# A change to a kernel

A Trainium2 kernel in raw Bass. Each change is traced through the code before it is run; then its result is given, and at the end why.

## The inputs

From the reference program:

~~~python
D_MODEL = 1024
BATCH = 1
SEQ = 256
DEPTH = 1
D_POOL = D_MODEL // 2
POOL_WINDOWS = (2, 4, 8, 16)
N_POOL_GROUPS = len(POOL_WINDOWS)
POOL_GROUP_DIM = D_POOL // N_POOL_GROUPS
V_HEAD_DIM = 64
N_HEADS = (D_MODEL // 2) // V_HEAD_DIM
D_ATTN = N_HEADS * V_HEAD_DIM
D_MIX = D_POOL + D_ATTN
QK_NOPE_DIM = 64
QK_ROPE_DIM = 32
QK_DIM = QK_NOPE_DIM + QK_ROPE_DIM
Q_LORA_RANK = D_MODEL // 4
KV_LORA_RANK = D_MODEL // 8
ROPE_THETA = 10000.0
Q_BLOCK = 128
D_IN_PROJ = D_POOL + Q_LORA_RANK + KV_LORA_RANK + QK_ROPE_DIM
N_EXPERTS = 32
TOP_K = 4
D_EXPERT = D_MODEL
SWIGLU_ALPHA = 1.702
SWIGLU_LIMIT = 7.0
MOE_BLOCK = 128
RMS_EPS = 1e-6
HEAD_DIM = 64
N_HEADS_2 = D_MODEL // HEAD_DIM
ML_HEADS = N_HEADS_2 // 4
FOX_HEADS = (N_HEADS_2 - ML_HEADS) // 2
MOBA_HEADS = N_HEADS_2 - ML_HEADS - FOX_HEADS
FOX_W = FOX_HEADS * HEAD_DIM
ML_W = ML_HEADS * HEAD_DIM
MOBA_W = MOBA_HEADS * HEAD_DIM
ML_CHUNK = 64
ML_CONV = 4
MOBA_BLOCK = 256
MOBA_TOPK = 3
ALIBI_MAX = 8.0
def setup_inputs(seed=0):
    out = dict(first_inputs(seed))
    for name, value in second_inputs(seed + 1).items():
        if name != "x":
            out[name + "_2"] = value
    return out
def setup_inputs(seed=0):
    import zlib
    import numpy as np
    out = dict(_drawn_inputs(seed))
    spreads = {}
    factors = {'b_gate_up': 8.0,
     'b_down': 8.0,
     'b_ada_2': 5.238,
     'norm1_g_2': 8.0,
     'norm2_g_2': 8.0,
     'fox_f_bias_2': 8.0,
     'fox_q_g_2': 8.0,
     'fox_k_g_2': 8.0,
     'ml_conv_b_2': 64.0,
     'ml_i_bias_2': 64.0,
     'ml_f_bias_2': 8.0,
     'ml_h_g_2': 53.041,
     'moba_q_g_2': 8.0,
     'moba_k_g_2': 8.0}
    for name, (base, spread) in spreads.items():
        noise = np.random.default_rng([zlib.crc32(name.encode()), seed]).standard_normal(out[name].shape)
        drawn = base * np.exp(spread * noise) if base else spread * noise
        out[name] = __import__('jax').numpy.asarray(drawn.astype(out[name].dtype))
    for name, factor in factors.items():
        out[name] = (out[name] * factor).astype(out[name].dtype)
    return out
~~~

## The kernel

This version passes the check below. Parts that the changes do not touch are left out, as marked.

~~~python
from contextlib import ExitStack
import concourse.bass as bass
from concourse import mybir
F32 = mybir.dt.float32
BF16 = mybir.dt.bfloat16
I32 = mybir.dt.int32
ALU = mybir.AluOpType
ACT = mybir.ActivationFunctionType
AX = mybir.AxisListType
P = 128
D = 1024
T = 256
NT = T // P
KD = D // P
EPS = 1e-6
# ... lines 16 to 19 left out
RSQRT_SCALE = -2.0 ** -13
# ... lines 21 to 25 left out
Q_LORA, KV_LORA, ROPE, NOPE, VDIM, HEADS = 256, 128, 32, 64, 64, 8
# ... lines 27 to 29 left out
EXPERTS, TOPK, FE = 32, 4, 1024
# ... lines 31 to 34 left out
HD = 64
# ... lines 36 to 43 left out
SLOTS, SLOT = 12, 2048
# ... lines 45 to 63 left out
N_IN1 = ADA_FIRST
N_QB = N_IN1 + len(IN1_CHUNKS) + ADA_NEXT - ADA_FIRST
N_KVB = N_QB + 1
# ... lines 67 to 73 stand in the diff
N_DN2 = N_GU2 + 2 * PAIRS
N_END = N_DN2 + FT // 2
def ada_at(i):
# ... lines 77 to 82 left out
def slot_of(n):
    return (n if n < N_MOE else n - LEAD) % SLOTS
def expert_slot(e, i):
    return (N_MOE + i - (0 if isinstance(e, int) and e == 0 else LEAD)) % SLOTS
# ... lines 87 to 102 left out
VEC_ROWS = {}
# ... lines 104 to 112 left out
CONST = {}
# ... lines 114 to 116 left out
for _name, _n in (("ident", P), ("ones", P), ("tri_inc", P), ("tri_exc", P), ("mask", P), ("iota", PASSES * P),
                  ("slope", NT * MOBA), ("bias_row", 16), ("inv", HALF), ("pass_expert", 96), ("pass_block", 96), ("pass_floor", 96),
                  ("pass_rank", 16), ("pick", EXPERTS + 1)):
    CONST[_name] = (_at, _n)
# ... lines 121 to 131 stand in the diff
out_half x_added scores_done rowmax_ready probs_ready smat_ready probs_turned pt_kept pv_done o_free att_rows att_turned att_cols
pool_steps up_steps o_up_steps o_steps parts_done parts_kept logits_done shifted exp_ready routed ranks_done
lists_ready bias_split
# ... lines 135 to 138 left out
moe_done x_summed x_squared z_ready ff_ready ff_ln decay_ready cum_done cum_kept cumt_turned bias_rows conv_in conv_turned
conv_sum conv_tanh conv_silu qk_sq w_scaled heads_ready heads_turned heads_cols ml_exp ml_m ml_guard ml_tanh
bcast_done bcast_kept y_turned y_kept gate_used silu_ready h_ready out_ready out_stored""".split()
class Steps:
    def __init__(self, eng, own, signals):
        self.eng, self.own, self.signals, self.n, self.told = eng, own, signals, 0, {}
    def step(self, ins):
        self.n += 1
        ins.then_inc(self.own, 1)
        self.eng.wait_ge(self.own, self.n)
    def tell(self, ins, name):
        self.told[name] = self.told.get(name, 0) + 1
        ins.then_inc(self.signals[name], 1)
        self.eng.wait_ge(self.signals[name], self.told[name])
def two_blocks(nc, ins, consts, band, out):
    with ExitStack() as ctx:
        def sb(name, shape, dt=F32):
            return ctx.enter_context(nc.sbuf_tensor(name, shape, dt))
        def sem(name):
            return ctx.enter_context(nc.semaphore(name))
        ring = sb("ring", [P, SLOTS, SLOT])
        x_sb = sb("x_sb", [P, NT, D])
        rows = sb("rows", [P, NT, D])
# ... lines 162 to 169 stand in the diff
        gate_b = sb("gate_b", [P, D])
# ... lines 171 to 177 stand in the diff
        c_rep = sb("c_rep", [P, KD, 32])
        wide = sb("wide", [P, 1036])
        router = sb("router", [P, KD, EXPERTS])
        wpool = sb("wpool", [P, GROUPS, P])
        maskb = sb("maskb", [P, P], BF16)
        rowb = sb("rowb", [P, 16], BF16)
        identb = sb("identb", [P, P], BF16)
        ms = sb("ms", [P, NSTAT])
        rs = sb("rs", [P, NSTAT])
        rsqrt_tmp = sb("rsqrt_tmp", [P, 48])
        rmax = sb("rmax", [P, 16, NT])
        nmax = sb("nmax", [P, 16, NT])
        psum_row = sb("psum_row", [P, 16, NT])
        rank = sb("rank", [P, NT, EXPERTS + 1])
        gates = sb("gates", [P, NT, EXPERTS + 1])
        pos_i = sb("pos_i", [P, NT], I32)
        lists = sb("lists", [1, 36], I32)
# ... lines 195 to 198 left out
        PS = ctx.enter_context(nc.psum_tensor("PS", [P, 8, 512], F32))
        sig = {name: sem(name) for name in SIGNALS}
# ... lines 201 to 203 left out
        def const(name, parts=P):
            a, n = CONST[name]
            return cst[0:parts, a:a + n]
        def col(name, i=0):
            return vcol[:, VEC_ROWS[name][0] + i:VEC_ROWS[name][0] + i + 1]
        def stat(tile, request):
            return tile[:, STAT_AT[request]:STAT_AT[request] + STAT_W[request]]
        ident, ones = const("ident"), const("ones")
# ... lines 212 to 224 left out
        rope_tmp = [rope_area[:, i * 256:(i + 1) * 256].rearrange("p (t h n) -> p t h n", t=NT, h=HEADS)
                    for i in range(4)]
        ang, turns = (rope_area[:, a:a + NT * HALF].rearrange("p (t n) -> p t n", t=NT) for a in (0, NT * HALF))
        att = rows[:, :, 0:512]
# ... lines 229 to 238 left out
        top = work[:, 6480:6496].rearrange("p (t e) -> p t e", t=NT)
        logit_parts = work[:, 7000:7000 + T]
        chosen = work[:, 6496:6560].rearrange("p (t e) -> p t e", t=NT)
# ... lines 242 to 253 stand in the diff
        proj = work[:, 0:NT * IN2].rearrange("p (t n) -> p t n", t=NT)
        tail = work[:, NT * IN2:7488]
# ... lines 256 to 263 left out
        sq_buf = [rows[:, 0, 0:768], rows[:, 1, 0:768], gfin[:, 0:768], wide[:, 0:768]]
# ... lines 265 to 273 left out
        def bank(b):
            return PS[:, b, :]
# ... lines 276 to 338 left out
        ATT_SCALE = {1: float(QK) ** -0.5, 2: float(HD) ** -0.5}
        block = ctx.enter_context(nc.Block())
        @block.sync
        def _(sp):
            def load(n):
                src, k, w = chunk_source(n)
# ... lines 345 to 347 left out
                sp.dma_start(dst, src).then_inc(landed[slot_of(n)], 16)
            def load_small(dst, src, name, **kw):
                sp.dma_start(dst, src, **kw).then_inc(sig[name], 16)
            def load_vec(name):
                at, n = VEC_ROWS[name]
# ... lines 353 to 359 left out
            for n in range(SLOTS):
                load(n)
                if n == 2:
                    load_small(cst[:, CONST_FIRST:NCONST], consts[:, CONST_FIRST:NCONST], "const2_in")
                    load_small(pos_i[:, :], ins["positions"][0].rearrange("(t p) -> p t", p=P), "pos_in",
                          allow_slow_non_contiguous=True)
                if n == 3:
                    for i in range(3):
                        load_small(bgu_f[32 * i:32 * i + 32, :], ins["b_gate_up"][0], "bgu_in")
                if n == 5:
                    load_small(band_sb, band, "band_in")
                if n == 7:
                    load_small(wpool[:, :, :], ins["w_pool"][0].rearrange("g c d -> c g d"), "wpool_in")
                if n == 8:
                    for j in range(4):
# ... lines 375 to 381 stand in the diff
                    continue
                if name in ("fox_q_g_2", "fox_k_g_2", "moba_q_g_2", "moba_k_g_2"):
                    load_small(vec[at:at + 1, 0:HD], src, "vec2_in")
                    load_small(vec[at:at + 1, HD:P], src, "vec2_in")
                elif name == "ml_conv_w_2":
                    load_small(vec[at:at + n, :], src[0].rearrange("j (c p) -> (j c) p", p=P), "vec2_in")
                else:
                    load_small(vec[at:at + n, :], src.rearrange("o (k p) -> (o k) p", p=P), "vec2_in")
            for n in range(SLOTS, N_MOE):
                load(n)
                if n == SLOTS:
                    for i in range(3):
                        load_small(bdown_f[32 * i:32 * i + 32, :], ins["b_down"][0], "bdown_in")
                if n == SLOTS + 2:
                    load_small(router[:, :, :].rearrange("p (j k) e -> p j (k e)", k=2), ins["w_router"][0].rearrange("(j p k) e -> p j (k e)", p=P, k=2), "router_in")
                    load_small(brouter[:, :], ins["b_router"][0].partition_broadcast(P), "brouter_in")
                if n == N_OUT1:
                    load_small(gfin[:, :], ins["g_final"].partition_broadcast(P), "gfin_in")
                    load_small(bias14[:, 0:6], ins["fox_f_bias_2"][0].partition_broadcast(P), "bias14_in")
                    load_small(bias14[:, 6:10], ins["ml_f_bias_2"][0].partition_broadcast(P), "bias14_in")
                    load_small(bias14[:, 10:14], ins["ml_i_bias_2"][0].partition_broadcast(P), "bias14_in")
# ... lines 403 to 406 left out
            def load_lead(dst, lo, wait, n):
                sp.wait_ge(sig[wait], n)
                row = gu_dram[4 + lo // (2 * SLOT), :, lo % (2 * SLOT):][:, 0:dst.shape[1]]
                sp.dma_start(dst, row).then_inc(sig["lead_in"], 16)
# ... lines 411 to 419 stand in the diff
                load_pair(2, c, N_MOE + SLOTS + c + 2 - (LEAD if c < LEAD else 0))
            with sp.Fori(3, EXPERTS) as e:
# ... lines 422 to 438 left out
        def _(pe):
# ... lines 440 to 454 left out
            pe.wait_ge(sig["const_in"], 16)
            pe.wait_ge(sig["vec_in"], 2 * 16)
            pe.wait_ge(sig["vec_a_in"], (len(VEC_FIRST) - 2) * 16)
            pe.transpose(bank(6)[:, 0:NVEC_FIRST], vec[0:NVEC_FIRST, :],
                         ident[0:NVEC_FIRST, 0:NVEC_FIRST]).then_inc(sig["vec_turned"], 1)
# ... lines 460 to 514 left out
            pe.wait_ge(sig["band_in"], 16)
# ... lines 516 to 532 left out
            pe.wait_ge(sig["wpool_in"], 16)
# ... lines 534 to 541 left out
            pe.wait_ge(sig["vec2_in"], VEC_DMAS * 16)
# ... lines 543 to 577 left out
            def attention_1(extra):
                heads = list(attention_heads(1))
                for i in range(HEADS + 2):
# ... lines 581 to 595 left out
                    if i >= 2:
# ... lines 597 to 602 left out
                        mm.then_inc(sig["pv_done"], 1)
# ... lines 604 to 656 left out
            pe.wait_ge(sig["router_in"], 16)
# ... lines 658 to 665 left out
            for t in range(NT):
                mm = pe.matmul(bank(5)[:, t * EXPERTS:(t + 1) * EXPERTS], logit_parts[:, t * P:(t + 1) * P],
                               const("pick")[:, 0:EXPERTS], start=True, stop=True)
            mm.then_inc(sig["logits_done"], 1)
            pe.wait_ge(sig["routed"], 1)
            pe.matmul(bank(5)[:, 0:32], const("tri_exc"), chosen[:, 0, :], start=True, stop=True)
            pe.matmul(bank(5)[:, 32:64], ones, chosen[:, 0, :], start=True, stop=False)
            pe.matmul(bank(5)[:, 32:64], const("tri_exc"), chosen[:, 1, :], start=False, stop=True)
            pe.matmul(bank(5)[:, 64:96], ones, chosen[:, 0, :], start=True, stop=False)
# ... lines 675 to 683 stand in the diff
                    for t in range(NT):
                        mm = pe.matmul(bank(2)[:, k * CAP:(k + 1) * CAP], rows[:, t, k * P:(k + 1) * P],
# ... lines 686 to 688 left out
            def moe_gate_up(weights, used):
                for b in range(2):
                    for h in range(2):
                        pe.matmul(bank(b)[CAP * h:CAP * (h + 1), :], sel_b[:, :],
                                  bias_b[:, b * FE + h * 512:b * FE + (h + 1) * 512], start=True, stop=False)
# ... lines 694 to 703 stand in the diff
                    mm = pe.transpose(bank(3)[:, t * P:(t + 1) * P], sel_s[:, t, :], ident)
                mm.then_inc(done, 1)
            def moe_turn_act(done):
                for j in range(4):
                    mm = pe.transpose(bank(0)[:, j * P:(j + 1) * P],
                                      act_buf.rearrange("p (q k) -> p q k", k=4)[:, :, j], ident)
                mm.then_inc(done, 1)
            def moe_down(weights, used):
# ... lines 712 to 714 left out
                for s in range(4):
                    w = weights(s)
                    for f in (2 * s, 2 * s + 1):
                        lhs = act_t[:, (f % 4) * P + CAP * (f // 4):][:, 0:CAP]
                        for h in range(2):
                            mm = pe.matmul(bank(3)[CAP * h:CAP * (h + 1), :], lhs,
                                           w[:, (f % 2) * D + h * 512:(f % 2) * D + (h + 1) * 512],
                                           start=False, stop=(f == 7))
                    used(mm, s)
            def moe_scatter(done, tiles=range(NT)):
                for t in tiles:
                    for h in range(2):
                        mm = pe.matmul(bank(4 + 2 * t + h), sel_t[CAP * h:CAP * (h + 1), t * P:(t + 1) * P],
# ... lines 728 to 737 stand in the diff
                    def get(i):
# ... lines 739 to 745 stand in the diff
                            pe.wait_ge(landed[s], expert_landings(e, c))
                        return ring[:, s, :]
                    return get
# ... lines 749 to 772 left out
            with pe.If(n_over > 0):
                with pe.Fori(0, OVER) as j:
                    with pe.If(j < n_over):
# ... lines 776 to 786 left out
                        moe_down(lambda s: ring[:, KD + s, :],
                                 lambda mm, s: mm.then_inc(sig["o_down"], 1) if s == 3 else None)
# ... lines 789 to 795 stand in the diff
                a, w = IN2_CHUNKS[c]
                n, b = N_IN2 + c, 4 + c % 2
# ... lines 798 to 806 left out
            def spread(g, j0, banks):
                for i, b in enumerate(banks):
                    j = j0 + i
                    mm = pe.matmul(bank(b), ident[:, 32 * j:32 * j + 1].to_broadcast([P, P]), mod[:, g, :],
# ... lines 811 to 819 left out
            def sum_decay():
# ... lines 821 to 823 left out
                pe.matmul(bank(7)[:, 16:26], const("tri_inc"), logf[:, 1, :], start=False, stop=True).then_inc(
# ... lines 825 to 847 left out
            def values(i):
# ... lines 849 to 858 left out
                mm.then_inc(sig["pv_done"], 1)
# ... lines 860 to 1010 left out
        def _(act):
            do = Steps(act, act_own, sig)
            for name in VEC_FIRST[2:]:
                at, n = VEC_ROWS[name]
                src = ins[name][0] if name == "b_pool" else ins[name].rearrange("o (k p) -> (o k) p", p=P)
                act.dma_start(vec[at:at + n, :], src).then_inc(sig["vec_a_in"], 16)
            turned = [0]
            def keep_cols(scale, shift=None):
                turned[0] += 1
                for k in range(4, KD):
                    act.wait_ge(sig["rows_turned"], 4 * (turned[0] - 1) + k // 2 + 1)
                    ins_ = nc.scalar.activation(cols[:, k, :], bank(k // 2)[:, (k % 2) * T:(k % 2 + 1) * T],
# ... lines 1023 to 1055 left out
            act.wait_ge(sig["bias_split"], 1)
# ... lines 1057 to 1060 left out
            def exps(i, head):
                g, _, _, _, _, ml, _ = head
                b = g % 2
                src = bank(6) if ml else bank(b)
# ... lines 1065 to 1071 left out
                for t in range(NT):
                    a, w = (0, P) if t == 0 else (P, T)
                    kw = {} if ml else {"accum_out": psum_row[:, i, t:t + 1]}
                    ins_ = nc.scalar.activation(dst[:, a:a + w], src[:, a:a + w], ACT.Exp, bias=nmax[:, i, t:t + 1],
                                                scale=1.0 if ml else ATT_SCALE[1 if g < HEADS else 2], **kw)
# ... lines 1077 to 1082 left out
            def keep_pt(g, b):
                act.wait_ge(sig["probs_turned"], g + 1)
                if g >= 2:
                    act.wait_ge(sig["pv_done"], g - 1)
# ... lines 1087 to 1100 left out
            for t in range(NT):
                ins_ = nc.scalar.activation(small[:, 8 + 4 * t:12 + 4 * t], top[:, t, 4:8], ACT.Exp,
# ... lines 1103 to 1106 left out
            def sigmoid(done):
                return nc.scalar.activation(sg, g_min, ACT.Sigmoid, scale=ALPHA).then_inc(done, 1)
# ... lines 1109 to 1113 left out
            nc.scalar.activation(yb, const("iota"), ACT.Copy, scale=0.0).then_inc(sig["yb_ready"], 1)
# ... lines 1115 to 1126 left out
            with act.If(n_over > 0):
                with act.Fori(0, OVER) as j:
                    with act.If(j < n_over):
# ... lines 1130 to 1132 left out
                        act.wait_ge(sig["o_clipped"], j + 1)
                        sigmoid(sig["o_sig"])
                        act.wait_ge(sig["o_act_turned"], j + 1)
# ... lines 1136 to 1148 stand in the diff
                do.step(nc.scalar.activation(logf, logf, ACT.Exp))
                do.tell(nc.scalar.activation(logf, logf, ACT.Ln, bias=1.0), "ff_ln")
            def squares(i):
                c = (C_FQ, C_BQ)[i]
                for t in range(NT):
                    do.tell(nc.scalar.activation(sq_buf[2 * i + t], proj[:, t, c:c + 768], ACT.Square), "qk_sq")
            def keep_soft(i, b):
                act.wait_ge(sig["heads_turned"], i + 1)
                gname = ("fox_q_g_2", "fox_k_g_2", "moba_q_g_2", "moba_k_g_2")
                for f in (2 * i, 2 * i + 1):
                    ins_ = nc.scalar.activation(qk[:, f, :], bank(b)[:, (f % 2) * T:(f % 2 + 1) * T], ACT.Copy,
                                                scale=col(gname[f // 3]))
                    if f % 2:
                        do.tell(ins_, "heads_cols")
                    else:
                        do.step(ins_)
# ... lines 1165 to 1183 left out
            def ml_finish():
                act.wait_ge(sig["ml_m"], 1)
                do.tell(nc.scalar.activation(guard, guard, ACT.Exp, scale=-1.0), "ml_guard")
                do.tell(nc.scalar.activation(proj[:, :, C_MO:C_MO + 256], proj[:, :, C_MO:C_MO + 256], ACT.Tanh,
                                             scale=0.5), "ml_tanh")
            def keep_y(n, b, ks):
                act.wait_ge(sig["y_turned"], n)
                for i, k in enumerate(ks):
                    scale = col("ml_h_g_2", k - 3) if k in (3, 4) else 1.0
                    ins_ = nc.scalar.activation(y_cols(k), bank(b)[:, i * T:(i + 1) * T], ACT.Copy, scale=scale)
                    if i < len(ks) - 1:
                        do.step(ins_)
                    else:
                        do.tell(ins_, "y_kept")
# ... lines 1198 to 1201 left out
                keep_pt(heads[i][0], 2)
            for c in range(R_GATES):
                keep_in2(c)
# ... lines 1205 to 1210 stand in the diff
            keep_soft(1, 7)
            keep_soft(2, 6)
            keep_in2(6)
# ... lines 1214 to 1255 left out
            for t in range(NT):
                for h in range(2):
                    act.wait_ge(sig["gate_used"], 2 * t + h + 1)
                    half = slice(h * 512, (h + 1) * 512)
                    do.tell(nc.scalar.activation(rows[:, t, half], x_sb[:, t, half], ACT.Square, scale=D ** -0.5,
                                                 accum_out=stat(ms, S_NORM2)[:, 2 * t + h:2 * t + h + 1]), "x_squared")
# ... lines 1262 to 1270 left out
            for i in range(4):
                t, h = divmod(i, 2)
                act.wait_ge(sig["out_ready"], i + 1)
                act.dma_start(out[0, t * P:(t + 1) * P, h * 512:(h + 1) * 512],
                              x_sb[:, t, h * 512:(h + 1) * 512]).then_inc(sig["out_stored"], 16)
            act.wait_ge(sig["out_stored"], 16 * 4)
        @block.vector
        def _(dve):
# ... lines 1279 to 1293 left out
            def rstd(request, n, first=0, width=None):
                at = slice(first, first + (width or STAT_W[request]))
                src, dst = stat(ms, request)[:, at], stat(rs, request)[:, at]
# ... lines 1297 to 1299 left out
            def norm_rows(request, t):
                do.step(v.tensor_tensor_reduce(out=rows[:, t, :], in0=x_sb[:, t, :], in1=x_sb[:, t, :], scale=1.0,
                                               scalar=0.0, op0=ALU.mult, op1=ALU.add,
                                               accum_out=stat(ms, request)[:, t:t + 1]))
                r_ = rstd(request, D, t, 1)
                dst, src = rows[:, t, :], x_sb[:, t, :]
                if request == S_FFN:
                    dst, src = dst.rearrange("p (j k q) -> p j k q", j=4, k=2), ffn_order(src)
                do.tell(v.tensor_scalar(dst, src, r_, None, ALU.mult), "rows_ready")
            turned = [0]
            def keep_cols(scale, shift=None):
                turned[0] += 1
                for k in range(4):
                    dve.wait_ge(sig["rows_turned"], 4 * (turned[0] - 1) + k // 2 + 1)
                    src = bank(k // 2)[:, (k % 2) * T:(k % 2 + 1) * T]
                    if shift:
                        ins_ = v.tensor_scalar(cols[:, k, :], src, scale(k), shift(k), ALU.mult, ALU.add)
                    else:
                        ins_ = v.tensor_scalar(cols[:, k, :], src, scale(k), None, ALU.mult)
                    do.tell(ins_, "cols_dve")
            dve.wait_ge(sig["x0_in"], 16)
# ... lines 1321 to 1323 left out
            dve.wait_ge(sig["x1_in"], 16)
            norm_rows(S_ATTN, 1)
            keep_cols(lambda k: col("g_attn_norm", k))
            dve.wait_ge(sig["const_in"], 16)
            dve.wait_ge(sig["const2_in"], 16)
# ... lines 1329 to 1331 left out
            dve.wait_ge(sig["pos_in"], 16)
# ... lines 1333 to 1346 left out
            for i, (a, w) in enumerate(((D_POOL, Q_LORA), (D_POOL + Q_LORA, KV_LORA))):
                for t in range(NT):
                    do.step(v.tensor_tensor_reduce(out=lat_rows[:, t, a - D_POOL:a - D_POOL + w],
                                                   in0=proj1[:, t, a:a + w], in1=proj1[:, t, a:a + w], scale=1.0 / w,
                                                   scalar=0.0, op0=ALU.mult, op1=ALU.add,
                                                   accum_out=st[:, 2 * i + t:2 * i + t + 1]))
# ... lines 1353 to 1408 left out
            def keep_ada(g):
                dve.wait_ge(sig["bada_in"], 64)
                dve.wait_ge(chunk_used, ada_at(KD * g + KD - 1) + 1)
                do.tell(v.tensor_tensor(mod[:, g, :], bank(7), mod[:, g, :], ALU.add), "ada_kept")
            def row_max(i, head):
# ... lines 1414 to 1425 left out
                for t in range(NT):
                    a, w = (0, P) if t == 0 else (P, T)
                    ins_ = v.tensor_tensor_reduce(
                        out=probs[:, g % 2, a:a + w], in0=bank(g % 2)[:, a:a + w], in1=ml_e[:, a:a + w],
                        scale=0.25 * float(HD) ** -0.5, scalar=0.0, op0=ALU.mult, op1=ALU.add,
                        accum_out=psum_row[:, i, t:t + 1])
# ... lines 1432 to 1435 left out
            def normalise(at, n, lo, hi, from_banks):
                for t in range(NT):
                    ins_ = v.tensor_tensor(rows[:, t, at:at + n * HD].rearrange("p (h d) -> p h d", h=n),
# ... lines 1439 to 1444 left out
            def group_end(lo, hi):
# ... lines 1446 to 1459 left out
                dve.wait_ge(sig["pv_done"], g + 1)
                normalise(lo * HD, n, lo, hi,
                          lambda t: bank(3)[:, 0:n * 2 * HD].rearrange("p (h t d) -> p h t d", t=NT, d=HD)[:, :, t, :])
            def attention_1(extra):
# ... lines 1464 to 1469 left out
                dve.wait_ge(sig["pv_done"], HEADS)
# ... lines 1471 to 1475 left out
            for t in range(NT):
                do.step(v.tensor_tensor_reduce(out=rows[:, t, 512:1024], in0=att[:, t, :], in1=att[:, t, :], scale=1.0,
                                               scalar=0.0, op0=ALU.mult, op1=ALU.add,
                                               accum_out=st[:, NT + t:NT + t + 1]))
# ... lines 1480 to 1490 left out
            for t in range(NT):
                for h in range(2):
                    part_done(0, t, h, N_OUT1 + 4)
                    xs = x_sb[:, t, h * 512:(h + 1) * 512]
# ... lines 1495 to 1534 left out
            flag, upto = small[0:1, 16:112], lr_row
# ... lines 1536 to 1541 left out
            def pick_gather(e, at, done):
                for t in range(NT):
                    ins_ = v.tensor_scalar(sel_g[:, t, :], iota[:, at], rank[:, t, bass.ds(e, 1)], None, ALU.is_equal)
                    if t:
                        ins_.then_inc(done, 1)
            def pick_scatter(e, at, done):
                for t in range(NT):
                    ins_ = v.tensor_scalar(sel_s[:, t, :], iota[:, at], rank[:, t, bass.ds(e, 1)],
                                           gates[:, t, bass.ds(e, 1)], ALU.is_equal, ALU.mult)
                    if t and done is not None:
                        ins_.then_inc(done, 1)
# ... lines 1553 to 1555 left out
            def keep_x(done):
                v.tensor_tensor(xg, bank(2).rearrange("p (k s) -> p k s", k=KD),
                                vcol[:, GFFN_AT:GFFN_AT + KD].unsqueeze(2).to_broadcast([P, KD, CAP]), ALU.mult).then_inc(done, 1)
            def gate_up(clipped, n, up_done, up_n):
# ... lines 1560 to 1563 left out
                v.scalar_tensor_tensor(out=u_clip, in0=u_clip, scalar=1.0, in1=g_min, op0=ALU.add,
                                       op1=ALU.mult).then_inc(up_done, 1)
            pick_gather(0, slice(0, CAP), sig["picked"])
            pick_bias(sel_b, 0, sig["selb_ready"])
            dve.wait_ge(sig["gathered"], 1)
            keep_x(sig["xg_ready"])
            keep_mod(2, 3)
            norm_gain(0, 8, "norm1_g_2")
# ... lines 1572 to 1587 stand in the diff
                pick_scatter(e, slice(0, P), sig["sel_ready"])
                pick_gather(e + 1, slice(0, CAP), sig["picked"])
                dve.wait_ge(chunk_used, e * SLOTS + (N_MOE + KD))
# ... lines 1591 to 1600 left out
            with dve.If(n_over > 0):
                with dve.Fori(0, OVER) as j:
                    with dve.If(j < n_over):
# ... lines 1604 to 1611 left out
                        keep_x(sig["o_xg"])
                        dve.wait_ge(sig["o_gu"], j + 1)
                        gate_up(sig["o_clipped"], j + 1, sig["o_up_steps"], j * 2 + 1)
# ... lines 1615 to 1648 stand in the diff
                c = (C_FQ, C_BQ)[i]
                for t in range(NT):
                    n = NT * i + t
                    dve.wait_ge(sig["qk_sq"], n + 1)
                    do.step(v.tensor_reduce(st[:, 12 * n:12 * n + 12],
                                            sq_buf[n].rearrange("p (h d) -> p h d", h=12), AX.X, ALU.add))
                r_ = rstd(S_HEADS, HD, 24 * i, 24)
                for t in range(NT):
                    view = proj[:, t, c:c + 768].rearrange("p (h d) -> p h d", h=12)
                    do.tell(v.tensor_tensor(view, view, r_[:, 12 * t:12 * t + 12].unsqueeze(2).to_broadcast([P, 12, HD]),
# ... lines 1659 to 1661 left out
            dve.wait_ge(sig["bias14_in"], 48)
            def bias_of(a, n):
                return bias14[:, a:a + n].unsqueeze(1).to_broadcast([P, NT, n])
            do.step(v.tensor_tensor(fg[:, :, 0:6], proj[:, :, C_FF:C_FF + FOX], bias_of(0, 6), ALU.add))
# ... lines 1666 to 1677 left out
            for i in range(3):
                part = bias_p[:, :, 16 * i:16 * i + 16]
# ... lines 1680 to 1691 left out
            def conv_channel(c):
                dst = qk[:, 12 + c, :]
                for j in range(CONV):
                    w_ = col("ml_conv_w_2", 4 * j + c)
                    src = conv_x[:, c, j:j + T]
# ... lines 1697 to 1699 left out
                    ins_ = v.scalar_tensor_tensor(out=dst, in0=src, scalar=w_, in1=dst, op0=ALU.mult, op1=ALU.add)
# ... lines 1701 to 1766 left out
            def add_product(base, t, tell, product, last_chunk):
                for h in range(2):
                    part_done(product, t, h, last_chunk)
                    xs = x_sb[:, t, h * 512:(h + 1) * 512]
                    do.tell(v.tensor_tensor(xs, bank(base + 2 * t + h), xs, ALU.add), tell)
# ... lines 1772 to 1778 stand in the diff
                rsqrt_column(r_[:, at], st[:, at], rsqrt_tmp[:, at])
                do.tell(v.tensor_scalar(rows[:, t, :], x_sb[:, t, :], r_[:, at], RSQRT_SCALE, ALU.mult, ALU.mult),
# ... lines 1781 to 1817 left out
def shape_constants():
    import numpy as np
    c = np.zeros((P, NCONST), np.float32)
    def put(name, a):
        at, n = CONST[name]
# ... lines 1823 to 1864 left out
~~~

## The check

Each version is built for the chip and then run in the instruction-level simulator with its race detector on. The run must end, and the outputs must be finite and agree with the reference within bounds. A version can fail by a data race, a semaphore race, a deadlock, NaN or inf, wrong values, a read of memory that it has not written, or a refusal by the build. The simulator fills memory that was never written with NaN and refuses most reads of bytes that still belong to an earlier tile.

## Change 1, to the kernel above

~~~diff
--- before.py
+++ after.py
@@ -67,7 +67,7 @@
 N_OUT1 = N_KVB + 1 + ADA_MID - ADA_NEXT
 N_MOE = N_OUT1 + 4 + len(ADA_CHUNKS) - ADA_MID
 assert N_MOE % 2 == 0
-LEAD = 4
+LEAD = 6
 N_IN2 = N_MOE + EXPERTS * SLOTS
 N_OUT2 = N_IN2 + len(IN2_CHUNKS)
 N_GU2 = N_OUT2 + 4
@@ -121,11 +121,11 @@
     _at += _n
 NCONST = _at
 CONST_FIRST = 2 * P
-STAT_W = (2, 4, 4, 2, 2, 2, 48, 8, 4)
+STAT_W = (2, 4, 4, 2, 6, 2, 48, 8, 4)
 STAT_AT = [sum(STAT_W[:i]) for i in range(len(STAT_W))]
 NSTAT = sum(STAT_W)
 S_ATTN, S_LAT, S_MIX, S_FFN, S_FINAL, S_NORM1, S_HEADS, S_ML, S_NORM2 = range(9)
-SIGNALS = """x0_in x1_in lead_in const_in const2_in band_in vec_in vec_a_in vec2_in pos_in wpool_in bias14_in gfin_in bada_in bgu_in bdown_in router_in
+SIGNALS = """x0_in x1_in lead_in x_spread const_in const2_in band_in vec_in vec_a_in vec2_in pos_in wpool_in bias14_in gfin_in bada_in bgu_in bdown_in router_in
 brouter_in vec_turned vec_cols vec2_turned vec2_cols c_ready rows_ready rows_turned cols_dve cols_act proj_kept
 lat_rows lat_turned lat_cols qkv_kept trig_arg trig_ready q_roped k_roped qk_turned q_cols k_cols
 diff_done diff_kept mixed_done pooled_kept pool_sq pool_sum pool_cols ada_kept mod_turned mod_cols
@@ -162,8 +162,8 @@
         cols = sb("cols", [P, KD, T])
         work = sb("work", [P, 7488])
         qk = sb("qk", [P, 16, T])
-        probs = sb("probs", [P, 2, 384])
-        probs_flat = probs[:, :, :].rearrange("p a b -> p (a b)")
+        spare = sb("spare", [P, 1024])
+        probs = spare[:, 0:768].rearrange("p (a b) -> p a b", a=2)
         pt = sb("pt", [P, 2, 384])
         mod = sb("mod", [P, 3, 512])
         gfin = sb("gfin", [P, D])
@@ -171,7 +171,7 @@
         bdown_b = sb("bdown_b", [96, D], BF16)
         cst = sb("cst", [P, NCONST])
         vec = sb("vec", [NVEC, P])
-        gffn = sb("gffn", [4, 2 * P])
+        gffn = spare[0:4, 768:1024]
         vcol = sb("vcol", [P, NVEC + KD])
         modc = sb("modc", [P, 48])
         modg = sb("modg", [P, 16])
@@ -242,12 +242,12 @@
         gexp = work[:, 6560:6624].rearrange("p (t e) -> p t e", t=NT)
         small = work[:, 6624:6752]
         lr_row, list_f = work[0:1, 7296:7392], work[0:1, 7392:7440]
-        list_eq, list_w = (buf[0:1, :, :].rearrange("p a b -> p (a b)").rearrange("p (j i) -> p j i", j=8)
-                           for buf in (pt, probs))
+        list_eq, list_w = (pt[0:1, i, :].rearrange("p (j i) -> p j i", j=4) for i in range(2))
         lead_a = qk[:, :, :].rearrange("p a b -> p (a b)")
         lead_b = work[:, 4288:4288 + SLOT]
         lead_c = cols[:, :, :].rearrange("p a b -> p (a b)")
-        lead_rows = [lead_a[:, 0:SLOT], lead_a[:, SLOT:2 * SLOT], lead_b, lead_c]
+        lead_d = x_sb[:, :, :].rearrange("p a b -> p (a b)")
+        lead_rows = [lead_a[:, 0:SLOT], lead_a[:, SLOT:2 * SLOT], lead_b, lead_c, lead_d, (gate_b[:, :], spare[:, :])]
         bias_b = wide[0:96, 0:1024].bitcast(BF16)
         bdown_f = gate_b[0:96, :]
         sq_rows = [cols[:, 4 * t:4 * t + 4, :].rearrange("p a b -> p (a b)") for t in range(NT)]
@@ -375,7 +375,7 @@
                         load_small(mod[32 * j:32 * j + 32, :, :],
                               ins["b_ada_2"][0].rearrange("(g j n) -> j g n", g=3, j=4)[j].partition_broadcast(32),
                               "bada_in")
-            load_small(gffn[:, :], ins["g_ffn_norm"].rearrange("o (j p) -> (o j) p", j=4), "vec2_in")
+            load_small(gffn, ins["g_ffn_norm"].rearrange("o (j p) -> (o j) p", j=4), "vec2_in")
             for name, (at, n) in VEC_ROWS.items():
                 src = ins[name]
                 if name in VEC_FIRST:
@@ -411,9 +411,12 @@
             load_pair(0, 0, N_MOE + 2 - SLOTS)
             load_lead(lead_a, 0, "scores_done", HEADS)
             load_lead(lead_b, 2 * SLOT, "pv_done", HEADS)
+            load_lead(gate_b[:, :], 5 * SLOT, "bias_split", 2)
+            load_lead(spare[:, :], 5 * SLOT + FE, "pv_done", HEADS)
             for c in range(2, SLOTS, 2):
                 load_pair(0, c, N_MOE + c + 2 - SLOTS)
             load_lead(lead_c, 3 * SLOT, "parts_done", 1)
+            load_lead(lead_d, 4 * SLOT, "x_spread", 1)
             for c in range(LEAD, SLOTS, 2):
                 load_pair(1, c, N_MOE + c + 2 - LEAD)
             for c in range(0, SLOTS, 2):
@@ -675,9 +678,14 @@
             pe.matmul(bank(5)[:, 64:96], ones, chosen[:, 1, :], start=False, stop=True).then_inc(sig["ranks_done"], 1)
             def zeros(n):
                 return identb[0:1, 1:2].to_broadcast([1, n])
-            def add_zero(*banks, **when):
+            def add_zero(*banks):
                 for b in banks:
-                    mm = pe.matmul(bank(b), zeros(P), zeros(512), **when)
+                    mm = pe.matmul(bank(b), zeros(P), zeros(512), start=False, stop=True)
+                return mm
+            def add_x(*banks):
+                for b in banks:
+                    t, h = divmod(b - 4, 2)
+                    mm = pe.matmul(bank(b), ident, x_sb[:, t, h * 512:(h + 1) * 512], start=True, stop=False)
                 return mm
             def moe_gather(done, tiles=range(KD)):
                 for k in tiles:
@@ -694,10 +702,10 @@
                 for k in range(KD):
                     w = weights(k)
                     for b in range(2):
+                        w_ = w[b] if isinstance(w, tuple) else w[:, b * FE:(b + 1) * FE]
                         for h in range(2):
                             mm = pe.matmul(bank(b)[CAP * h:CAP * (h + 1), :], xg[:, k, :],
-                                           w[:, b * FE + h * 512:b * FE + (h + 1) * 512],
-                                           start=False, stop=(k == KD - 1))
+                                           w_[:, h * 512:(h + 1) * 512], start=False, stop=(k == KD - 1))
                     used(mm, k)
             def moe_turn_sel(done):
                 for t in range(NT):
@@ -728,10 +736,10 @@
                                        yb[CAP * h:CAP * (h + 1), :], start=False, stop=False)
                 mm.then_inc(done, 1)
             turn_mod(2, 3)
-            add_zero(4, 6, 7, start=True, stop=False)
+            add_x(4, 6, 7)
             pe.wait_ge(sig["picked"], 1)
             moe_gather(sig["gathered"])
-            add_zero(5, start=True, stop=False)
+            add_x(5).then_inc(sig["x_spread"], 1)
             pe.wait_ge(sig["bias_split"], 2)
             def expert(e):
                 def weights(first):
@@ -739,7 +747,7 @@
                         c = first + i
                         if isinstance(e, int) and e == 1 and c < LEAD:
                             if c == 0:
-                                pe.wait_ge(sig["lead_in"], 16 * 3)
+                                pe.wait_ge(sig["lead_in"], 16 * 6)
                             return lead_rows[c]
                         s = expert_slot(e, c)
                         if c % 2 == 0:
@@ -789,7 +797,7 @@
                         pe.wait_ge(sig["o_yb"], j + 1)
                         moe_scatter(sig["o_scattered"])
             for t in range(NT):
-                add_zero(4 + 2 * t, 5 + 2 * t, start=False, stop=True).then_inc(sig["moe_done"], 1)
+                add_zero(4 + 2 * t, 5 + 2 * t).then_inc(sig["moe_done"], 1)
             turn_rows(6)
             need_cols()
             def in2(c, t):
@@ -1136,13 +1144,24 @@
                         keep_act(sig["o_actt"])
                         act.wait_ge(sig["o_down"], j + 1)
                         keep_y(sig["o_yb"])
-            for i in range(2 * NT):
-                t = i % NT
-                act.wait_ge(sig["x_summed" if i < NT else "z_ready"], t + 1)
-                do.tell(nc.scalar.activation(sq_rows[t], x_sb[:, t, :] if i < NT else rows[:, t, :], ACT.Square,
+            def square_x(t, h):
+                do.tell(nc.scalar.activation(sq_rows[t][:, h * 512:(h + 1) * 512], bank(4 + 2 * t + h), ACT.Square,
                                              scale=D ** -0.5,
-                                             accum_out=stat(ms, S_FINAL if i < NT else S_NORM1)[:, t:t + 1]),
-                        "x_squared")
+                                             accum_out=stat(ms, S_FINAL)[:, 2 * t + h:2 * t + h + 1]), "x_squared")
+            def square_z(t):
+                act.wait_ge(sig["z_ready"], 2 * t + 2)
+                do.tell(nc.scalar.activation(sq_rows[t], rows[:, t, :], ACT.Square, scale=D ** -0.5,
+                                             accum_out=stat(ms, S_NORM1)[:, t:t + 1]), "x_squared")
+            act.wait_ge(sig["moe_done"], 1)
+            square_x(0, 1)
+            act.wait_ge(sig["z_ready"], 1)
+            square_x(0, 0)
+            act.wait_ge(sig["moe_done"], 2)
+            square_x(1, 1)
+            square_z(0)
+            act.wait_ge(sig["z_ready"], 3)
+            square_x(1, 0)
+            square_z(1)
             keep_cols(lambda k: modg[:, k:k + 1], lambda k: modc[:, k:k + 1])
             def log_sigmoid():
                 act.wait_ge(sig["ff_ready"], 1)
@@ -1205,6 +1224,7 @@
                 if c == 1:
                     keep_bcast(1, (6, 7))
                 if c == R_FOX - 1:
+                    act.wait_ge(sig["x_summed"], NT)
                     squares(0)
             log_sigmoid()
             keep_soft(0, 6)
@@ -1572,16 +1592,16 @@
             norm_gain(1, 32, "norm2_g_2")
             do.step(v.tensor_tensor_scan(out=upto, data0=ones[0:1, 0:96], data1=flag, initial=0.0,
                                          op0=ALU.mult, op1=ALU.add))
-            for half in range(2):
-                pass_rank = const("pass_rank", 1)[:, 8 * half:8 * half + 8]
-                do.step(v.tensor_tensor(list_eq, upto.unsqueeze(1).to_broadcast([1, 8, 96]),
-                                        pass_rank.unsqueeze(2).to_broadcast([1, 8, 96]), ALU.is_equal))
-                do.step(v.tensor_tensor(list_eq, list_eq, flag.unsqueeze(1).to_broadcast([1, 8, 96]), ALU.mult))
+            for part in range(4):
+                pass_rank = const("pass_rank", 1)[:, 4 * part:4 * part + 4]
+                do.step(v.tensor_tensor(list_eq, upto.unsqueeze(1).to_broadcast([1, 4, 96]),
+                                        pass_rank.unsqueeze(2).to_broadcast([1, 4, 96]), ALU.is_equal))
+                do.step(v.tensor_tensor(list_eq, list_eq, flag.unsqueeze(1).to_broadcast([1, 4, 96]), ALU.mult))
                 for i, name in enumerate(("pass_expert", "pass_block")):
-                    do.step(v.tensor_tensor(list_w, list_eq, const(name, 1).unsqueeze(1).to_broadcast([1, 8, 96]),
+                    do.step(v.tensor_tensor(list_w, list_eq, const(name, 1).unsqueeze(1).to_broadcast([1, 4, 96]),
                                             ALU.mult))
-                    at = 16 * i + 8 * half
-                    do.step(v.tensor_reduce(list_f[:, at:at + 8], list_w, AX.X, ALU.add))
+                    at = 16 * i + 4 * part
+                    do.step(v.tensor_reduce(list_f[:, at:at + 4], list_w, AX.X, ALU.add))
             do.step(v.tensor_copy(list_f[:, 32:33], upto[:, 95:96]))
             do.tell(v.tensor_copy(lists[:, 0:33], list_f[:, 0:33]), "lists_ready")
             with dve.Fori(0, EXPERTS) as e:
@@ -1615,34 +1635,33 @@
                         dve.wait_ge(sig["o_up_steps"], j * 2 + 2)
                         dve.wait_ge(sig["o_sig"], j + 1)
                         v.tensor_tensor(act_buf, u_clip, sg, ALU.mult).then_inc(sig["o_act"], 1)
+            dve.wait_ge(sig["gfin_in"], 16)
             for t in range(NT):
                 dve.wait_ge(sig["moe_done"], t + 1)
                 for h in range(2):
-                    xs = x_sb[:, t, h * 512:(h + 1) * 512]
-                    ins_ = v.tensor_tensor(xs, bank(4 + 2 * t + h), xs, ALU.add)
                     if h:
-                        do.tell(ins_, "x_summed")
-                    else:
-                        do.step(ins_)
-            dve.wait_ge(sig["gfin_in"], 16)
-            for t in range(NT):
-                do.tell(v.tensor_tensor(rows[:, t, :], x_sb[:, t, :], gfin[:, :], ALU.mult), "z_ready")
-            mean_x, mean_z, both = stat(ms, S_FINAL), stat(ms, S_NORM1), stat(rs, S_NORM1)
+                        dve.wait_ge(sig["x_squared"], 2 * t + 1)
+                    half = slice(h * 512, (h + 1) * 512)
+                    do.tell(v.tensor_tensor(rows[:, t, half], bank(4 + 2 * t + h), gfin[:, half], ALU.mult), "z_ready")
+            halves_x, mean_x = stat(ms, S_FINAL)[:, 0:4], stat(ms, S_FINAL)[:, 4:6]
+            mean_z, both = stat(ms, S_NORM1), stat(rs, S_NORM1)
             for t in range(NT):
                 at = slice(t, t + 1)
-                dve.wait_ge(sig["x_squared"], NT + t + 1)
-                do.step(v.tensor_scalar(mean_x[:, at], mean_x[:, at], EPS, None, ALU.add))
+                dve.wait_ge(sig["x_squared"], 2 * t + 4)
+                do.step(v.scalar_tensor_tensor(out=mean_x[:, at], in0=halves_x[:, 2 * t:2 * t + 1], scalar=EPS,
+                                               in1=halves_x[:, 2 * t + 1:2 * t + 2], op0=ALU.add, op1=ALU.add))
                 do.step(v.scalar_tensor_tensor(out=mean_z[:, at], in0=mean_x[:, at], scalar=EPS, in1=mean_z[:, at],
                                                op0=ALU.mult, op1=ALU.add))
                 rsqrt_column(both[:, at], mean_z[:, at], rsqrt_tmp[:, at])
                 do.tell(v.tensor_scalar(rows[:, t, :], rows[:, t, :], both[:, at], RSQRT_SCALE, ALU.mult, ALU.mult),
                         "rows_ready")
             keep_cols(lambda k: modg[:, k:k + 1], lambda k: modc[:, k:k + 1])
-            r_ = stat(rs, S_FINAL)
+            r_ = stat(rs, S_FINAL)[:, 0:NT]
             rsqrt(r_, mean_x, rsqrt_tmp[:, 0:NT])
-            for t in range(NT):
-                do.step(v.scalar_tensor_tensor(out=x_sb[:, t, :], in0=x_sb[:, t, :], scalar=r_[:, t:t + 1],
-                                               in1=gfin[:, :], op0=ALU.mult, op1=ALU.mult))
+            do.step(v.reciprocal(mean_z, both))
+            do.step(v.scalar_tensor_tensor(out=r_, in0=r_, scalar=1.0 / RSQRT_SCALE, in1=mean_z, op0=ALU.mult, op1=ALU.mult))
+            for t in range(NT):
+                do.tell(v.tensor_scalar(x_sb[:, t, :], rows[:, t, :], r_[:, t:t + 1], None, ALU.mult), "x_summed")
             do.step(v.memset(conv_x[:, :, 0:3], 0.0))
             def head_norms(i):
                 st = stat(ms, S_HEADS)
@@ -1772,7 +1791,7 @@
             st, r_ = stat(ms, S_NORM2), stat(rs, S_NORM2)
             for t in range(NT):
                 add_product(4, t, "gate_used", 1, N_OUT2 + 4)
-                dve.wait_ge(sig["x_squared"], 2 * NT + 2 * t + 2)
+                dve.wait_ge(sig["x_squared"], 6 + 2 * t + 2)
                 at = slice(2 * t, 2 * t + 1)
                 do.step(v.scalar_tensor_tensor(out=st[:, at], in0=st[:, at], scalar=EPS,
                                                in1=st[:, 2 * t + 1:2 * t + 2], op0=ALU.add, op1=ALU.add))
~~~

### Trace

1. Hunks in order.
- `LEAD` 4 to 6: ring slots of everything past expert 0.
- `STAT_W[4]` 2 to 6: `ms` and `rs` grow 16 bytes each. One semaphore, `x_spread`, is added.
- `probs` and `gffn` become views of a new `spare` [P, 1024]; `probs_flat` goes.
- `list_eq`, `list_w` move into the two halves of `pt`; `lead_rows` gains `lead_d` (= `x_sb`) and `(gate_b, spare)`.
- SP: three more `load_lead` calls, on `bias_split`, `pv_done` and `x_spread`.
- PE: `add_x` seeds banks 4 to 7 with x; `moe_gate_up` accepts a tuple; `lead_in` wait becomes 96.
- ACT: squares of x read from PSUM banks; a wait on `x_summed` before `squares(0)`.
- DVE: lists in four parts; z from PSUM; `x_sb` rebuilt from `rows`; later `x_squared` count is 6+2t+2.

2. Space. `probs` was 3072 bytes and `gffn` 1024 bytes reserved on every partition; `spare` is 4096. Net growth is the 32 bytes of `ms` and `rs`. The total cannot be formed, and the growth is small.

3. Do the six lead rows hold the right weights? `row = gu_dram[4 + lo // (2 * SLOT), :, lo % (2 * SLOT):]`. lead_a: row 4, columns 0 to 4095. lead_b: row 5 at 0. lead_c: row 5 at 2048. lead_d at 8192: row 6 at 0, width 2048. gate_b at 10240: row 6 at 2048, width 1024. spare at 11264: row 6 at 3072, width 1024. So chunk 5 is gate half in `gate_b`, up half in `spare`, and `w[b]` with b = 0, 1 picks exactly those. Other weights keep `w[:, b * FE:(b + 1) * FE]`. The DMAs are six; `16 * 6` equals the full sum, so it implies that all have landed.

4. Ring with LEAD 6. Expert 1 chunk 6 gets slot N_MOE+0 (mod 12), last held by expert 0 chunk 0; the wait is N_MOE+6+2-6 = N_MOE+2, both chunks of the pair consumed. Chunk 10 goes to N_MOE+4 and waits N_MOE+6. Expert 2 chunk 0 gets slot N_MOE-6, i.e. N_MOE+6, held by expert 0 chunk 6; the wait N_MOE+12+2-6 = N_MOE+8 is right. Expert 2 chunk 6 reuses expert 1 chunk 6's slot and waits N_MOE+20, right. Parity stays even, so pairs remain adjacent. The bodies of `expert_landings` and the `Fori(3, EXPERTS)` loop are left out; nothing printed has a literal 4 in place of LEAD.

5. Are the new lead buffers free when overwritten? `spare`: `pv_done` at HEADS comes from the last PV matmul, after PE has read every block 1 `probs`, and the `vec2_in` wait on PE that precedes the turn of `gffn` stands before attention. Matmuls complete in program order, as the Trainium skill's TensorE page states. `list_w`, which would have written `probs` later on DVE, has moved to `pt`. Block 2 writes `probs` only after `moe_done`.
`gate_b`: `bdown_f` is its earlier tenant. The DMA waits for `bias_split` 2, the same count PE needs before it uses the split biases; the increments are in left-out lines. Its next printed use is the block 2 gate.

6. `x_sb` as `lead_d`: who still reads x? `add_x(4, 6, 7)` and `add_x(5).then_inc(sig["x_spread"], 1)` are PE reads, and the increment sits on the last one, so all four are complete. DVE's earlier reads, `norm_rows(S_FFN, ...)`, precede `routed`, for which PE waits before `add_x`. This also orders DVE's writes of `x_sb` ahead of PE. Later uses of `x_sb` in the old tail (sum, z, squares, final scale) are all replaced in the diff. The rewritten `x_sb` comes after `moe_done`, hence after PE's weight reads of expert 1.

7. Could SP deadlock? Before `lead_d` SP waits for `bias_split` and for chunk counts up to N_MOE (c = 10: N_MOE+10+2-12). `bdown_in` is loaded at n = SLOTS, long before. `x_spread` needs `picked` and the gather, not any expert chunk. No cycle is visible.

8. `add_x` values. out[m, n] = sum of ident[k, m]·x[k, n] = x; `divmod(b - 4, 2)` gives bank 4 → (0,0), 5 → (0,1), 6 → (1,0), 7 → (1,1), matching `4 + 2 * t + h`. Each `start=True` covers a full bank, 128 partitions by 512 fp32 words, and scatters follow with `start=False`. Bank 5's rank results are consumed before `picked`, and the seeding of bank 5 still follows the gather. The operands are fp32 from SBUF, legal. `add_zero` closes with `stop=True`.

9. PSUM sharing at the tail.
- `moe_done` 1: ACT squares bank 5 (x_squared 1) while DVE multiplies bank 4 (z_ready 1). PE meanwhile is on banks 6 and 7.
- DVE h=1 waits `x_squared` 1, then takes bank 5. ACT waits `z_ready` 1, then takes bank 4 (x_squared 2).
- `moe_done` 2: ACT takes bank 7 (x_squared 3); DVE takes bank 6 (z_ready 3), then waits for 2·1+1 = 3 before bank 7.
- `square_z(0)` waits z_ready 2 (x_squared 4); bank 6 on ACT waits z_ready 3 (5); `square_z(1)` waits 4 (6).
No two engines share a bank at once, and neither side waits in a circle. DVE then waits 4 and 6, exactly each tile's halves and z. The later wait is 6+2t+2: 8 and 10, with ACT telling twice per tile. PE's in2 writes to banks 4 and 5 follow `rows_ready`, which follows these reads.

10. `rows` overwritten early? The overflow gather reads `rows`, and `moe_done` comes after it in PE order, so DVE's z write is safe. `sq_rows` aliases `cols`, last read by PE as `lead_c` before `moe_done`.

11. Arithmetic. mean_x = half0 + EPS + half1; columns 0:4 and 4:6 fit width 6. `rows` is z·both·RS. `r_` becomes r·(1/RS)/both, so rows·r_ = z·r = x·gfin·r, the old result. The old code used `r_` from `rsqrt` without RSQRT_SCALE and `rsqrt_column` with it, so the scale appears once. `mean_z` and `both` are [P, 2], and mean_z is dead by then. Steps separate each dependent pair.

12. `squares(0)` writes `rows` halves on ACT while DVE may still read them for `x_sb`: `act.wait_ge(sig["x_summed"], NT)` closes it with two tells. DVE reaches those tells after its `keep_cols`, which needs only PE, so ACT cannot block it. `gfin` is now read only for z, before `z_ready` 4, which ACT waited for.

13. Lists: four parts of 4×96 = 384 fit `pt[0:1, i, :]`; `at = 16 * i + 4 * part` covers 0 to 15 and 16 to 31. `pt` was last read by PE before `pv_done`. `probs_flat` has no printed use left; one in an omitted line would be a name error, but the printed code gives no sign of it.

14. Nothing found fails. The riskiest access is the `lead_d` DMA over the live residual `x_sb`, closed by `add_x(5).then_inc(sig["x_spread"], 1)` with SP's wait; next is ACT/DVE alternation on banks 4 to 7, closed by the counts of step 9. The residual risk lies in omitted landing counts and the `bias_split` increments. The forecast is a pass.

Verdict before the run: it passes the check (chance of passing: 83 in 100).

### Result

The version passed the check.

## Why change 1 passed

A near version failed with a data race:

~~~text
PsumBankConflict: PSUM bank conflict (core 0): Activation READ(PS) and the earlier DVE READ(PS) both use PSUM bank 4, partitions 0-31, and nothing orders them: the earlier instruction is DVE instruction #603 and engine Activation is only synchronized with DVE instructions through #601.
Prior Instruction I-3936 : DVE TensorTensor wait:S[moe_done]>=1 out=[dt.float32@rows_set:[[2048, 128], [1, 1024]]] in=[dt.float32@PS_set+2048:[[4096, 128], [1, 1024]], dt.float32@gfin_set:[[1024, 128], [1, 1024]]] op=AluOpType.mult  update:S[z_ready]++1
[cut]
~~~

From that version to this one (the hunks that bear on the fault; 3 others are left out):

~~~diff
--- before.py
+++ after.py
@@ -1145,11 +1145,22 @@
                         act.wait_ge(sig["o_down"], j + 1)
                         keep_y(sig["o_yb"])
-            for t in range(NT):
-                for src, ready, request in ((PS[:, 4 + 2 * t:6 + 2 * t, :], "moe_done", S_FINAL),
-                                            (rows[:, t, :].rearrange("p (h n) -> p h n", h=2), "z_ready", S_NORM1)):
-                    act.wait_ge(sig[ready], t + 1)
-                    do.tell(nc.scalar.activation(sq_rows[t].rearrange("p (h n) -> p h n", h=2), src, ACT.Square,
-                                                 scale=D ** -0.5, accum_out=stat(ms, request)[:, t:t + 1]),
-                            "x_squared")
+            def square_x(t, h):
+                do.tell(nc.scalar.activation(sq_rows[t][:, h * 512:(h + 1) * 512], bank(4 + 2 * t + h), ACT.Square,
+                                             scale=D ** -0.5,
+                                             accum_out=stat(ms, S_FINAL)[:, 2 * t + h:2 * t + h + 1]), "x_squared")
+            def square_z(t):
+                act.wait_ge(sig["z_ready"], 2 * t + 2)
+                do.tell(nc.scalar.activation(sq_rows[t], rows[:, t, :], ACT.Square, scale=D ** -0.5,
+                                             accum_out=stat(ms, S_NORM1)[:, t:t + 1]), "x_squared")
+            act.wait_ge(sig["moe_done"], 1)
+            square_x(0, 1)
+            act.wait_ge(sig["z_ready"], 1)
+            square_x(0, 0)
+            act.wait_ge(sig["moe_done"], 2)
+            square_x(1, 1)
+            square_z(0)
+            act.wait_ge(sig["z_ready"], 3)
+            square_x(1, 0)
+            square_z(1)
             keep_cols(lambda k: modg[:, k:k + 1], lambda k: modc[:, k:k + 1])
             def log_sigmoid():
@@ -1628,11 +1639,16 @@
             for t in range(NT):
                 dve.wait_ge(sig["moe_done"], t + 1)
-                do.tell(v.tensor_tensor(rows[:, t, :].rearrange("p (h n) -> p h n", h=2), PS[:, 4 + 2 * t:6 + 2 * t, :],
-                                        gfin[:, :].rearrange("p (h n) -> p h n", h=2), ALU.mult), "z_ready")
-            mean_x, mean_z, both = stat(ms, S_FINAL), stat(ms, S_NORM1), stat(rs, S_NORM1)
+                for h in range(2):
+                    if h:
+                        dve.wait_ge(sig["x_squared"], 2 * t + 1)
+                    half = slice(h * 512, (h + 1) * 512)
+                    do.tell(v.tensor_tensor(rows[:, t, half], bank(4 + 2 * t + h), gfin[:, half], ALU.mult), "z_ready")
+            halves_x, mean_x = stat(ms, S_FINAL)[:, 0:4], stat(ms, S_FINAL)[:, 4:6]
+            mean_z, both = stat(ms, S_NORM1), stat(rs, S_NORM1)
             for t in range(NT):
                 at = slice(t, t + 1)
-                dve.wait_ge(sig["x_squared"], 2 * t + 2)
-                do.step(v.tensor_scalar(mean_x[:, at], mean_x[:, at], EPS, None, ALU.add))
+                dve.wait_ge(sig["x_squared"], 2 * t + 4)
+                do.step(v.scalar_tensor_tensor(out=mean_x[:, at], in0=halves_x[:, 2 * t:2 * t + 1], scalar=EPS,
+                                               in1=halves_x[:, 2 * t + 1:2 * t + 2], op0=ALU.add, op1=ALU.add))
                 do.step(v.scalar_tensor_tensor(out=mean_z[:, at], in0=mean_x[:, at], scalar=EPS, in1=mean_z[:, at],
                                                op0=ALU.mult, op1=ALU.add))
~~~

The place most easily broken is the tail, where ACT squares the sums in PSUM banks 4 to 7 while DVE multiplies the same banks by `gfin`. The near version let both engines start on `moe_done` alone. Its DVE instruction I-3936 carries `wait:S[moe_done]>=1` and reads 1024 columns of `PS`, so banks 4 and 5 at once; the ACT read of bank 4, likely the square over `PS[:, 4 + 2 * t:6 + 2 * t, :]`, had nothing ordering it after that instruction. Two reads suffice: the Trainium skill's PSUM page counts read against read by two engines in one bank and quadrant as a collision.

This version splits the work by bank and crosses it. ACT begins with `square_x(0, 1)` on bank 5 while DVE takes bank 4. ACT enters bank 4 only after `act.wait_ge(sig["z_ready"], 1)`, and DVE enters bank 5 only after `dve.wait_ge(sig["x_squared"], 2 * t + 1)`, which is 1. For t = 1 ACT squares bank 7 as count 3, which DVE awaits before bank 7, and ACT awaits `z_ready` 3 before bank 6. `do.tell` puts each increment on the reading instruction, so it marks completion. The two wait chains never close a circle.

On a chip. No chip run of this version is shown, and a pass in the simulator leaves that open.

The trace in hindsight. The forecast was right. Step 9 decided it, with every bank and count correct on recount: `x_squared` 1 to 6, DVE waits 1, 3, 4, 6, later 8 and 10. Step 14 ranked the `lead_d` overwrite as riskiest and these banks second; the near run shows the banks were the live risk. One sentence of step 5 is wrong: it calls the block 2 gate the "next printed use" of `gate_b`, but no later use of `gate_b` is printed. Steps 4, 5 and 13 rested partly on left-out lines (landing counts, the `bias_split` increments, possible other uses of `probs_flat`); the pass settles these for the simulator.

To carry over. When a change makes two engines read the same PSUM results directly, walk both engines bank by bank and require a completion wait between their visits to each shared bank, even if both only read.
